# A change to a kernel

A Trainium2 kernel in Tile for eight cores. Each change is traced through the code before it is run; then its result is given, and at the end why.

## The inputs

From the reference program:

~~~python
D_MODEL = 1024
BATCH = 1
SEQ = 1024
DEPTH = 1
CHUNK = 64
N_META = 16
EPS = 1e-6
ATT_HEADS = 8
ATT_KV_HEADS = 2
ATT_HEAD_DIM = 64
WINDOW = 128
WINDOW_CHUNKS = WINDOW // CHUNK
GLA_HEADS = 4
GLA_DK = 64
GLA_DV = 128
GLA_GATE_RANK = 16
GLA_GATE_TEMP = 16.0
D_FF = 2816
ATT_Q = ATT_HEADS * ATT_HEAD_DIM
ATT_KV = ATT_KV_HEADS * ATT_HEAD_DIM
GLA_QK = GLA_HEADS * GLA_DK
GLA_V = GLA_HEADS * GLA_DV
SPLITS = (ATT_Q, ATT_KV, ATT_KV, GLA_QK, GLA_QK, GLA_V, GLA_V, GLA_GATE_RANK, D_MODEL, D_MODEL)
D_IN = ATT_Q + 2 * ATT_KV + 2 * GLA_QK + 2 * GLA_V + GLA_GATE_RANK + 2 * D_MODEL
kernel_name = "hybrid_swa_sink_alibi_gla_macaron_meta"
_drawn_inputs = setup_float32
def setup_float32(seed: int = 0) -> dict:
    key = jax.random.key(0)
    ks = jax.random.split(key, 24)
    f32 = jnp.float32
    def nrm(k, shape, scale):
        return jax.random.normal(k, shape, f32) * scale
    def gain(k, shape):
        return 1.0 + 0.02 * jax.random.normal(k, shape, f32)
    return {
        "x": nrm(ks[0], (BATCH, SEQ, D_MODEL), 1.0),
        "meta_tokens": nrm(ks[1], (N_META, D_MODEL), 1.0),
        "ffn1_norm": gain(ks[2], (DEPTH, D_MODEL)),
        "ffn1_w_gate": nrm(ks[3], (DEPTH, D_MODEL, D_FF), D_MODEL ** -0.5),
        "ffn1_w_up": nrm(ks[4], (DEPTH, D_MODEL, D_FF), D_MODEL ** -0.5),
        "ffn1_w_down": nrm(ks[5], (DEPTH, D_FF, D_MODEL), D_FF ** -0.5),
        "mix_norm": gain(ks[6], (DEPTH, D_MODEL)),
        "w_in": nrm(ks[7], (DEPTH, D_MODEL, D_IN), D_MODEL ** -0.5),
        "gla_gate_w": nrm(ks[8], (DEPTH, GLA_GATE_RANK, GLA_QK), GLA_GATE_RANK ** -0.5),
        "gla_gate_b": nrm(ks[9], (DEPTH, GLA_QK), 0.1),
        "gla_out_norm": gain(ks[10], (DEPTH, GLA_DV)),
        "att_sinks": nrm(ks[11], (DEPTH, ATT_HEADS), 1.0),
        "w_branch_att": nrm(ks[12], (DEPTH, ATT_Q, D_MODEL), ATT_Q ** -0.5),
        "w_branch_gla": nrm(ks[13], (DEPTH, GLA_V, D_MODEL), GLA_V ** -0.5),
        "w_out": nrm(ks[14], (DEPTH, D_MODEL, D_MODEL), D_MODEL ** -0.5),
        "ffn2_norm": gain(ks[15], (DEPTH, D_MODEL)),
        "ffn2_w_gate": nrm(ks[16], (DEPTH, D_MODEL, D_FF), D_MODEL ** -0.5),
        "ffn2_w_up": nrm(ks[17], (DEPTH, D_MODEL, D_FF), D_MODEL ** -0.5),
        "ffn2_w_down": nrm(ks[18], (DEPTH, D_FF, D_MODEL), D_FF ** -0.5),
        "final_norm": gain(ks[19], (D_MODEL,)),
    }
def setup_float32(seed=0):
    import zlib
    import numpy as np
    out = dict(_drawn_inputs(seed))
    spreads = {}
    factors = {'ffn1_norm': 5.711,
     'mix_norm': 4.098,
     'gla_gate_b': 3.993,
     'gla_out_norm': 8.0,
     'att_sinks': 64.0,
     'ffn2_norm': 20.742,
     'final_norm': 8.045}
    for name, (base, spread) in spreads.items():
        noise = np.random.default_rng([zlib.crc32(name.encode()), seed]).standard_normal(out[name].shape)
        drawn = base * np.exp(spread * noise) if base else spread * noise
        out[name] = __import__('jax').numpy.asarray(drawn.astype(out[name].dtype))
    for name, factor in factors.items():
        out[name] = (out[name] * factor).astype(out[name].dtype)
    return out
def setup_inputs():
    return {k: jnp.asarray(v).astype(jnp.bfloat16) for k, v in setup_float32(0).items()}
~~~

## The kernel

This version passes the check below. Parts that the changes do not touch are left out, as marked.

~~~python
import numpy as np
from concourse import bass, mybir
from concourse.libnrt import (
    PhysicalAddress,
    get_dma_mask_from_physical,
    logical_to_physical_core_id,
)
F32 = mybir.dt.float32
BF16 = mybir.dt.bfloat16
AF = mybir.ActivationFunctionType
ALU = mybir.AluOpType
ET = mybir.EngineType
EPS = 1e-6
NEG = -1.0e30
DEPTH = 3
def input_shard_spec():
    return {
        "x": (None, ("core_a", "core_b"), None),
        "ffn1_w_gate": (None, None, "hbm"),
        "ffn1_w_up": (None, None, "hbm"),
        "ffn1_w_down": (None, "hbm", None),
        "ffn2_w_gate": (None, None, "hbm"),
        "ffn2_w_up": (None, None, "hbm"),
        "ffn2_w_down": (None, "hbm", None),
    }
def _target(arm, rank):
    lg = arm.logical - arm.logical % 8 + rank
    ph = logical_to_physical_core_id(lg, arm.node_id_4, trn_type="TRN2")
    pa = PhysicalAddress.from_phys(ph)
    return pa, get_dma_mask_from_physical(arm.pa.phys, ph)
def _mask_between(arm, src, dst):
    base = arm.logical - arm.logical % 8
    s = logical_to_physical_core_id(base + src, arm.node_id_4, trn_type="TRN2")
    d = logical_to_physical_core_id(base + dst, arm.node_id_4, trn_type="TRN2")
    return get_dma_mask_from_physical(s, d)
def _bits(mask):
    return bin(mask).count("1")
def kernel(tc, ins, outs):
    nc = tc.nc
    out = outs[0]
    PE, ACT, DVE, POOL, SP = nc.tensor, nc.scalar, nc.vector, nc.gpsimd, nc.sync
# ... lines 42 to 64 left out
    with pool_w as W, pool_a as A, pool_p as P, tc.manual_schedule():
        def sb(shape, dt, tag, bufs=1):
            return A.tile(shape, dt, tag=tag, name=tag, bufs=bufs)
        def ps():
            return P.tile([128, 512], F32, tag="mm", name="mm", bufs=6)
        def pt():
            return P.tile([128, 8, 128], BF16, tag="tr", name="tr", bufs=2)
        bulk = []
        def after(inst, other):
            tc.add_manual_dep(
                inst, other.name,
                mybir.DependencyInfo(mybir.DependencyClass.Sync, mybir.DependencyReason.DATA), reason="pace the weight stream",
            )
        marks = {}
        def wload(dst, src, depth=DEPTH):
            d = SP.dma_start(out=dst, in_=src)
            if len(bulk) >= depth:
                after(d.ins, bulk[-depth])
            bulk.append(d.ins)
        x = ins["x"]
        wg = W.tile([128, 8, 1408], BF16, tag="wg", name="wg1")
        wu = W.tile([128, 8, 1408], BF16, tag="wu", name="wu1")
        wd = W.tile([128, 11, 1024], BF16, tag="wd", name="wd1")
        def wview(n):
            return tuple(ins[f"ffn{n}_w_{w}"][0].rearrange("(k p) n -> p k n", p=128) for w in ("gate", "up", "down"))
# ... lines 90 to 92 left out
        identt = sb([128, 128], BF16, "ident")
        ident = identt[:]
# ... lines 95 to 102 left out
        POOL.dma_start(out=metai[:], in_=ins["meta_tokens"][:, :])
# ... lines 104 to 108 left out
        caus_t = cstt[:, 544:672]
        reset_t = cstt[:, 672:960]
        blk_t = cstt[:, 960:968]
        def wt(shape, tag, name):
            return W.tile(shape, BF16, tag=tag, name=name)
        sect = ((1792, 2320), (512, 1280), (1280, 1792), (0, 512), (2320, 3344), (3344, 4368))
        wis = [wt([128, 8, b - a], "wi%d" % i, "wi%d" % i) for i, (a, b) in enumerate(sect)]
        def wi(k, c0, c1):
            for t, (a, b) in zip(wis, sect):
                if a <= c0 and c1 <= b:
                    return t[:, k, c0 - a : c1 - a]
            raise ValueError((c0, c1))
# ... lines 121 to 147 left out
        def extra(t, a, k):
            return t[:, 8192 + a : 8192 + a + k * 128].rearrange("p (k n) -> p k n", k=k)
        gts = extra(mo, 0, 16)
        att = extra(mo, 2048, 4)
        ya = extra(mo, 2560, 4)
        pT = extra(mb, 0, 16).rearrange("p (s h) n -> p s h n", s=2)
        yb = extra(mb, 2048, 4)
        og = extra(mb, 2560, 4)
# ... lines 156 to 190 left out
        with cc_guard as cc:
            sem = list(cc.sems)
            def pair_send(pieces):
                for arm in tc.SwitchCoreId([ET.Pool], n=256):
                    me = arm.logical % 8
                    pa, mask_ = _target(arm, me ^ 1)
                    for dst, src, s in pieces:
                        cc.remote_dma(dst, src, remote_sem=s, pid=pa.pnc, routing_id=pa.rid, dma_engine_mask=mask_)
                for dst, src, s in pieces:
                    cc.wait_inc(s, 16, acquire=[dst])
            def ring_send(dst, src, s):
                for arm in tc.SwitchCoreId([ET.Pool], n=256):
                    me = arm.logical % 8
                    pa, mask_ = _target(arm, (me + 1) % 8)
                    cc.remote_dma(dst, src, remote_sem=s, pid=pa.pnc, routing_id=pa.rid, dma_engine_mask=mask_)
                    cc.wait_inc(s, _bits(_mask_between(arm, (me + 7) % 8, me)), acquire=[dst])
# ... lines 207 to 214 left out
            def powrs(dst, src, n, width):
                t = sb(list(src.shape), F32, "powt", bufs=2)
                POOL.tensor_scalar(out=t[:], in0=src, scalar1=1.0 / n, scalar2=EPS, op0=ALU.mult, op1=ALU.add)
                POOL.tensor_tensor(out=dst, in0=t[:], in1=mhalf[0 : src.shape[0], 0:width], op=ALU.pow)
# ... lines 219 to 221 left out
            def bcast(dst, col, n):
                dg = sb([128, 128], F32, "diag", bufs=2)
                DVE.tensor_scalar(out=dg[0:n, 0:n], in0=ident[0:n, 0:n], scalar1=col, scalar2=None, op0=ALU.mult)
                PE.matmul(dst, ones_f[0:n, :], dg[0:n, 0:n], start=True, stop=True)
# ... lines 226 to 229 left out
            def bc(col, n):
                return col.unsqueeze(2).to_broadcast([128, 4, n])
            px = [pt(), pt()]
            pxm = P.tile([128, 8, 128], BF16, tag="mm", name="pxm", bufs=6)
            ptv = P.tile([128, 8, 128], BF16, tag="mm", name="ptv", bufs=6)
# ... lines 235 to 251 left out
            hT = sb([128, 11, 272], BF16, "hT")
            def ffn_mm(p, wgu, i, f, rhs_of, c0, c1):
                for k in range(8):
                    PE.matmul(p[:, c0:c1], wgu(i, k, f), rhs_of(k), start=(k == 0), stop=(k == 7))
            def ffn_act(pg, pu, n, r, hdst):
                tg = sb([128, 272], F32, "sc", bufs=3)
                DVE.tensor_tensor(out=tg[:, 0:n], in0=pg[:, 0:n], in1=r, op=ALU.mult)
                sg = sb([128, 272], BF16, "sg", bufs=2)
                ACT.activation(out=sg[:, 0:n], in_=tg[:, 0:n], func=AF.Silu)
                su = sb([128, 272], BF16, "su", bufs=2)
                DVE.scalar_tensor_tensor(out=su[:, 0:n], in0=pu[:, 0:n], scalar=0.5, in1=r, op0=ALU.mult, op1=ALU.mult)
                DVE.tensor_tensor(out=hdst, in0=su[:, 0:n], in1=sg[:, 0:n], op=ALU.mult)
            w1 = lambda i, k, f: (wg, wu)[i][:, k, f * 128 : (f + 1) * 128]
            first = []
            for f in range(11):
# ... lines 267 to 272 left out
                if f == 1:
                    p_ = P.tile([128, 512], F32, tag="tr", name="trf", bufs=2)
# ... lines 275 to 277 left out
                    rb1 = sb([128, 272], F32, "kcat")
# ... lines 279 to 317 left out
            def pst():
                return P.tile([128, 512], F32, tag="tr", name="trf", bufs=2)
            def sumsq(sq, n):
                p_ = pst()
                for k in range(8):
                    PE.matmul(p_[:, 0:1], sq[:, k, 0:128], ones_b[:, 0:1], start=(k == 0), stop=(k == 7))
                if n > 128:
                    for k in range(8):
                        PE.matmul(p_[0 : n - 128, 1:2], sq[:, k, 128:n], ones_b[:, 0:1], start=(k == 0), stop=(k == 7))
                return p_
            def rstd_cols(p_, n):
                w = 2 if n > 128 else 1
                c = sb([128, 2], F32, "ncol", bufs=2)
                POOL.memset(c[:], 1.0)
                DVE.tensor_copy(out=c[:, 0:1], in_=p_[:, 0:1])
                if n > 128:
                    DVE.tensor_copy(out=c[0 : n - 128, 1:2], in_=p_[0 : n - 128, 1:2])
                powrs(c[:, 0:w], c[:, 0:w], 1024, w)
                return c
            def rstd_rows(c, n):
                p_ = pst()
                bcast(p_[:, 0:128], c[:, 0:1], 128)
                if n > 128:
                    bcast(p_[:, 128:n], c[0 : n - 128, 1:2], n - 128)
                return p_
            def proj_fm(dst, cols, n0, n1):
                for k in range(8):
                    PE.matmul(dst, cols(k), u[:, k, n0:n1], start=(k == 0), stop=(k == 7))
            def proj_tm(dst, c0, c1, t0, t1):
                for k in range(8):
                    PE.matmul(dst, u[:, k, t0:t1], wi(k, c0, c1), start=(k == 0), stop=(k == 7))
            def wcols(c0, c1):
                return lambda k: wi(k, c0, c1)
            pga = ps()
# ... lines 352 to 366 left out
            def rbx(k, n=128):
                return rb[:, 0:n].unsqueeze(1).to_broadcast([128, k, n])
            paq = [ps(), ps()]
            def aq_mm(i):
                for j in range(2):
                    proj_fm(paq[i][:, j * 128 : j * 128 + 128], wcols(i * 256 + j * 128, i * 256 + j * 128 + 128), 0, 128)
            aq_mm(0)
            DVE.tensor_tensor(out=glow[0:16, :], in0=pga[0:16, 0:144], in1=rb[0:16, :], op=ALU.mult)
            kcat = sb([128, 2, 272], BF16, "kcat")
# ... lines 376 to 387 left out
            def aq_out(i):
                DVE.scalar_tensor_tensor(
                    out=aq[:, 2 * i : 2 * i + 2, :], in0=paq[i][:, 0:256].rearrange("p (a n) -> p a n", a=2), scalar=0.125, in1=rbx(2),
                    op0=ALU.mult, op1=ALU.mult,
                )
            aq_out(0)
            pgv = ps()
            proj_tm(pgv[:, 0:512], 1280, 1792, 0, 128)
            aq_mm(1)
            az = sb([128, 2, 144], F32, "az")
            ACT.activation(out=az[:], in_=pzv, func=AF.Abs)
            ACT.activation(out=az[:], in_=az[:], func=AF.Exp, scale=-1.0)
            ACT.activation(out=az[:], in_=az[:], func=AF.Ln, bias=1.0)
            um = sb([128, 8, 16], BF16, "um")
            DVE.tensor_tensor(out=um[:], in0=u[:, :, 128:144], in1=rb[:, 128:144].unsqueeze(1).to_broadcast([128, 8, 16]), op=ALU.mult)
            umr = sb([128, 8, 8, 16], BF16, "t10")
            ACT.activation(func=AF.Copy, out=umr[:], in_=um[:].unsqueeze(2).to_broadcast([128, 8, 8, 16]))
            gv = sb([128, 512], BF16, "gv")
            ACT.activation(out=gv[:], in_=pgv[:], func=AF.Copy, scale=rc)
            pma = ps()
            for k in range(8):
                PE.matmul(
                    pma[:, 0:128], umr[:, k].rearrange("p h m -> p (h m)"), wi(k, 640, 768), start=(k == 0), stop=(k == 7),
                )
            DVE.scalar_tensor_tensor(out=az[:], in0=pzv, scalar=0.0, in1=az[:], op0=ALU.min, op1=ALU.subtract)
            cb = sb([128, 2, 144], F32, "cb")
            DVE.tensor_tensor_scan(
                out=cb[:].rearrange("p b n -> p (b n)"), data0=reset_t, data1=az[:].rearrange("p b n -> p (b n)"),
                initial=0.0, op0=ALU.mult, op1=ALU.add,
            )
            eb = sb([128, 2, 128], F32, "eb")
            enb = sb([128, 2, 144], F32, "az")
            ed = sb([128, 2, 144], F32, "ed")
            cb4 = cb[:, :, 0:128].rearrange("p b (c n) -> p b c n", c=2)
            ed4 = ed[:, :, 0:128].rearrange("p b (c n) -> p b c n", c=2)
            DVE.tensor_tensor(out=ed4, in0=cb4[:, :, :, 63:64].to_broadcast([128, 2, 2, 64]), in1=cb4, op=ALU.subtract)
            DVE.tensor_tensor(out=ed[:, :, 128:144], in0=cb[:, :, 143:144].to_broadcast([128, 2, 16]), in1=cb[:, :, 128:144], op=ALU.subtract)
            ACT.activation(out=ed[:], in_=ed[:], func=AF.Exp, scale=1.0 / 16)
            ACT.activation(out=eb[:], in_=cb[:, :, 0:128], func=AF.Exp, scale=1.0 / 16)
            def kcat_own(g):
                for t in range(2):
                    DVE.tensor_tensor(
                        out=kcat[t * 64 : t * 64 + 64, g, 128:272], in0=pk[g * 64 : g * 64 + 64, 0:144],
                        in1=rb[g * 64 : g * 64 + 64, :], op=ALU.mult,
                    )
            kcat_own(0)
            bsum = sb([128, 2], F32, "bsum")
            DVE.tensor_tensor(out=bsum[:], in0=cb[:, :, 63], in1=cb[:, :, 127], op=ALU.add)
            DVE.tensor_copy(out=mine[:, 256:258], in_=bsum[:])
            kd = sb([128, 2, 144], BF16, "kd")
# ... lines 438 to 440 left out
            aq_out(1)
            ACT.activation(out=enb[:, :, 0:128], in_=cb[:, :, 0:128], func=AF.Exp, scale=-1.0 / 16)
            mavr = sb([128, 128], BF16, "mavr")
            ACT.activation(out=mavr[:], in_=pma[:, 0:128], func=AF.Copy)
            ACT.preload_act_table_set("exp_and_others")
            for g in range(2):
                for t in range(2):
                    POOL.tensor_copy(out=kcat[t * 64 : t * 64 + 64, g, 0:128], in_=kvp[g * 64 : g * 64 + 64, 0:128])
            ebr = sb([128, 2, 128], F32, "ed")
            POOL.tensor_tensor(out=ebr[:], in0=eb[:], in1=rbx(2), op=ALU.mult)
            ke = sb([128, 2, 128], BF16, "ke")
            POOL.tensor_tensor(out=ke[:], in0=gk[:, :, 0:128], in1=enb[:, :, 0:128], op=ALU.mult)
            mavm = sb([128, 8, 64], BF16, "t8")
            POOL.tensor_tensor(
                out=mavm[:].rearrange("p (g j) v -> p g j v", g=2),
                in0=mavr[:].rearrange("p (g v) -> p g v", g=2).unsqueeze(2).to_broadcast([128, 2, 4, 64]),
                in1=blk_t.rearrange("p (g j) -> p g j", g=2).unsqueeze(3).to_broadcast([128, 2, 4, 64]), op=ALU.mult,
            )
            p_ = pt()
            for b in range(2):
                PE.transpose(p_[:, b, :], kd[:, b, 0:128], ident)
            for b in range(2):
                PE.transpose(p_[0:16, 2 + b, :], kd[:, b, 128:144], ident)
            kdt = sb([128, 4, 128], BF16, "zb")
            DVE.tensor_copy(out=kdt[:, 0:2, :], in_=p_[:, 0:2, :])
            pgq = ps()
            def gq_mm(b):
                proj_fm(pgq[:, b * 128 : (b + 1) * 128], wcols(768 + b * 128, 896 + b * 128), 0, 128)
# ... lines 469 to 471 left out
            esk = sb([128, 8], F32, "esk")
            rsm = sb([128, 8], F32, "rsm")
            pb = sb([128, 8, 272], BF16, "t3")
            def score_mm(h):
                rows = slice((h % 2) * 64, (h % 2) * 64 + 64)
                p_ = ps()
                PE.matmul(p_[:, 0:272], aq[rows, h // 2, :], kcat[rows, h // 4, :], start=True, stop=True)
                return p_
            def score_out(h, p_):
                sc = sb([128, 272], F32, "sc", bufs=3)
                DVE.tensor_tensor_reduce(
                    out=sc[:], in0=p_[:, 0:272], in1=bias[:, h, :], scale=-1.0, scalar=nsink[:, h : h + 1],
                    op0=ALU.add, op1=ALU.min, accum_out=nmx[:, h : h + 1],
                )
                ACT.activation(out=pb[:, h, :], in_=sc[:], func=AF.Exp, scale=-1.0, bias=nmx[:, h : h + 1], accum_out=sm_[:, h : h + 1])
            kv0 = sb([128, 2, 128], F32, "kv0")
            sm = sb([128, 2, 128], F32, "sm")
            pk0, pk1 = ps(), ps()
            for b in range(2):
                PE.matmul(pk0[:, b * 256 : (b + 1) * 256], kdt[0:64, b, :], gv[0:64, b * 256 : (b + 1) * 256], start=True, stop=True)
                PE.matmul(pk1[:, b * 256 : (b + 1) * 256], kdt[64:128, b, :], gv[64:128, b * 256 : (b + 1) * 256], start=True, stop=True)
            gq_mm(1)
            ps0 = score_mm(0)
            ps1 = score_mm(1)
            def diag(p, h):
                v = p[:, 0:512].rearrange("p (b w) -> p b w", b=2)
                return v[h * 64 : (h + 1) * 64, :, h * 128 : (h + 1) * 128]
            for h in range(2):
                ACT.activation(out=kv0[h * 64 : (h + 1) * 64], in_=diag(pk0, h), func=AF.Copy)
            for b in range(2):
                for h in range(2):
                    rows = slice(h * 64, (h + 1) * 64)
                    gate_i = DVE.scalar_tensor_tensor(
                        out=mine[rows, b * 128 : 128 + b * 128], in0=kv0[rows, b, :], scalar=eb[rows, b, 127:128],
                        in1=pk1[rows, b * 256 + h * 128 : b * 256 + (h + 1) * 128], op0=ALU.mult, op1=ALU.add,
                    )
            cc.remote_dma_broadcast_einops(every[:], mine[:], remote_sem=sem[2], repeat="R p f -> S p R f")
            cc.wait_inc(sem[2], 16, acquire=[every[:]])
            after(bulk[marks["wb"]], gate_i.ins)
            score_out(0, ps0)
            qe = sb([128, 2, 128], BF16, "qe")
            DVE.scalar_tensor_tensor(out=qe[:], in0=pgq[:, 0:256].rearrange("p (b n) -> p b n", b=2), scalar=0.125, in1=ebr[:], op0=ALU.mult, op1=ALU.mult)
            score_out(1, ps1)
            DVE.tensor_copy(out=kdt[0:16, 2:4, :], in_=p_[0:16, 2:4, :])
            mgv = sb([16, 512], BF16, "t2")
            pmv = ps()
            for k in range(8):
                PE.matmul(pmv[0:16, :], um[:, k, :], wi(k, 1280, 1792), start=(k == 0), stop=(k == 7))
            ACT.activation(out=mgv[:], in_=pmv[0:16, :], func=AF.Copy)
            for h in (2, 3, 4, 5):
                score_out(h, score_mm(h))
            rch = sb([128, 1], F32, "rch")
            POOL.tensor_scalar(out=rch[:], in0=rc, scalar1=0.5, scalar2=None, op0=ALU.mult)
            pgr = ps()
            proj_tm(pgr[:, 0:512], 1792, 2304, 0, 128)
            sgr = sb([128, 512], BF16, "sgr")
            tgr = sb([128, 512], BF16, "t1")
            ps6, ps7 = score_mm(6), score_mm(7)
            ACT.activation(out=tgr[:], in_=pgr[:], func=AF.Tanh, scale=rch[:])
            score_out(6, ps6)
            score_out(7, ps7)
            DVE.scalar_tensor_tensor(out=sgr[:], in0=tgr[:], scalar=1.0, in1=pgr[:], op0=ALU.add, op1=ALU.mult)
            pkm = ps()
            for b in range(2):
                PE.matmul(pkm[:, b * 256 : (b + 1) * 256], kdt[0:16, 2 + b, :], mgv[:, b * 256 : (b + 1) * 256], start=True, stop=True)
            pat = []
            for par in range(2):
                p_ = ps()
                rows = slice(par * 64, par * 64 + 64)
                for b in range(2):
                    PE.matmul(p_[:, b * 128 : (b + 1) * 128], ke[rows, b, :], qe[rows, b, :], start=True, stop=True)
                pat.append(p_)
            DVE.tensor_tensor(out=esk[:], in0=nmx[:], in1=nsink[:], op=ALU.subtract)
            ACT.activation(out=esk[:], in_=esk[:], func=AF.Exp)
            for h in range(2):
                ACT.activation(out=sm[h * 64 : (h + 1) * 64], in_=diag(pkm, h), func=AF.Copy)
            DVE.tensor_tensor(out=rsm[:], in0=sm_[:], in1=esk[:], op=ALU.add)
            DVE.reciprocal(out=rsm[:], in_=rsm[:])
            for h in range(8):
                if h in (5, 7):
                    ACT.activation(out=pb[:, h, :], in_=pb[:, h, :], func=AF.Copy, scale=rsm[:, h : h + 1])
                else:
                    (POOL if h == 6 else DVE).tensor_scalar(out=pb[:, h, :], in0=pb[:, h, :], scalar1=rsm[:, h : h + 1], scalar2=None, op0=ALU.mult)
            def gates_mm(q4, p_=None, blocks=range(4)):
                p_ = p_ or ps()
                for i in blocks:
                    c0 = 2320 + (q4 * 4 + i) * 128
                    proj_fm(p_[:, i * 128 : (i + 1) * 128], wcols(c0, c0 + 128), 0, 128)
                return p_
            def gates_out(q4, p_):
                gz = sb([128, 4, 128], BF16, "sc", bufs=3)
                DVE.tensor_tensor(out=gz[:], in0=p_[:].rearrange("p (a n) -> p a n", a=4), in1=rbx(4), op=ALU.mult)
                ACT.activation(out=gts[:, q4 * 4 : q4 * 4 + 4, :], in_=gz[:], func=AF.Tanh, scale=0.5)
            pg0 = gates_mm(0)
            pTm = sb([128, 128], BF16, "pTm")
            pTp = [pt(), pt()]
            pmt = P.tile([128, 8, 128], BF16, tag="mm", name="pmt", bufs=6)
            for s in range(2):
                for h in range(8):
                    PE.transpose(pTp[s][:, h, :], pb[:, h, s * 128 : (s + 1) * 128], ident)
            mc = sb([128, 8, 16], BF16, "um")
            POOL.tensor_copy(out=mc[:], in_=pb[:, :, 256:272])
            PE.transpose(pmt[:, 0, :], mc[:].rearrange("p h m -> p (h m)"), ident)
            ACT.activation(out=pT[:, 0], in_=pTp[0][:], func=AF.Copy)
            DVE.tensor_copy(out=pT[:, 1], in_=pTp[1][:])
            ACT.activation(out=pTm[:], in_=pmt[:, 0, :], func=AF.Copy)
            S = sm
            ball = sb([128, 2, 8], F32, "ball")
            pref = sb([128, 2, 8], F32, "pref")
            wgt = sb([128, 2, 8], F32, "wgt")
            POOL.memset(ball[:], 0.0)
            ebv = every[:, 0:7, 256:260].rearrange("p j c -> p c j")
            wmask = rkt[:, 1:8].unsqueeze(1).to_broadcast([128, 2, 7])
            DVE.tensor_tensor(out=ball[:, :, 1:8], in0=ebv[:, 0:2], in1=ebv[:, 2:4], op=ALU.add)
            DVE.tensor_tensor(out=ball[:, :, 1:8], in0=ball[:, :, 1:8], in1=wmask, op=ALU.mult)
            DVE.tensor_tensor_scan(
                out=pref[:].rearrange("p b j -> p (b j)"), data0=rkt[:, 8:24], data1=ball[:].rearrange("p b j -> p (b j)"),
                initial=0.0, op0=ALU.mult, op1=ALU.add,
            )
            DVE.tensor_tensor(out=wgt[:], in0=pref[:, :, 7:8].to_broadcast([128, 2, 8]), in1=pref[:], op=ALU.subtract)
            ACT.activation(out=wgt[:], in_=wgt[:], func=AF.Exp, scale=1.0 / 16)
            for par in range(2):
                DVE.tensor_tensor(
                    out=att.rearrange("p (b t) n -> p t b n", t=2)[:, par], in0=pat[par][:, 0:256].rearrange("p (b n) -> p b n", b=2),
                    in1=caus_t.unsqueeze(1).to_broadcast([128, 2, 128]), op=ALU.mult,
                )
            gates_out(0, pg0)
            pg1 = gates_mm(1)
            pg2 = gates_mm(2)
            po = ps()
            for g in range(2):
                hs = slice(4 * g, 4 * g + 4)
                o_ = po[g * 64 : g * 64 + 64, :]
                PE.matmul(o_, kvp[:, 128 + g * 64 : 192 + g * 64], pT[:, 0, hs, :].rearrange("p h n -> p (h n)"), start=True, stop=False, skip_group_check=True)
                PE.matmul(o_, kvo[:, 128 + g * 64 : 192 + g * 64], pT[:, 1, hs, :].rearrange("p h n -> p (h n)"), start=False, stop=False, skip_group_check=True)
                for j in range(4):
                    PE.matmul(o_[:, j * 128 : (j + 1) * 128], mavm[:, g * 4 + j, :], pTm[:], start=False, stop=(j == 3), skip_group_check=True)
            DVE.tensor_tensor(out=wgt[:, :, 1:8], in0=wgt[:, :, 1:8], in1=wmask, op=ALU.mult)
            half_eng = (DVE, DVE)
            for b in range(2):
                half_eng[b].tensor_scalar(out=S[:, b, :], in0=S[:, b, :], scalar1=wgt[:, b, 0:1], scalar2=None, op0=ALU.mult)
            for j in range(7):
                for b in range(2):
                    half_eng[b].scalar_tensor_tensor(
                        out=S[:, b, :], in0=every[:, j, b * 128 : (b + 1) * 128], scalar=wgt[:, b, j + 1 : j + 2], in1=S[:, b, :],
                        op0=ALU.mult, op1=ALU.add,
                    )
            gates_out(1, pg1)
            ACT.activation(out=ya.rearrange("p j n -> p (j n)"), in_=po[:], func=AF.Copy)
            for h in range(2):
                rows = slice(h * 64, h * 64 + 64)
                cols = slice(h * 128, h * 128 + 128)
                ACT.activation(out=sbd[rows, 0, :, cols], in_=S[rows, :, :], func=AF.Copy)
                for b in range(2):
                    DVE.scalar_tensor_tensor(
                        out=sbd[rows, 1, b, cols], in0=S[rows, b, :], scalar=eb[rows, b, 63:64], in1=kv0[rows, b, :],
                        op0=ALU.mult, op1=ALU.add,
                    )
            gates_out(2, pg2)
            h1g = sb([128, 8, 128], F32, "t4")
            POOL.tensor_tensor(out=h1g[:], in0=h1[:, :, 0:128], in1=gcol[:, 16:24].unsqueeze(2).to_broadcast([128, 8, 128]), op=ALU.mult)
            mixed = sb([128, 8, 128], BF16, "t10")
            def branch(w, y, half, g0, dst):
                p_ = ps()
                for i in range(4):
                    m = half * 4 + i
                    for k in range(4):
                        PE.matmul(p_[:, i * 128 : (i + 1) * 128], w[:, k, m * 128 : (m + 1) * 128], y[:, k, :], start=(k == 0), stop=(k == 3))
                g_ = gts[:, g0 + half * 4 : g0 + half * 4 + 4, :].rearrange("p a n -> p (a n)")
                DVE.scalar_tensor_tensor(out=dst, in0=g_, scalar=1.0, in1=p_[:], op0=ALU.add, op1=ALU.mult)
            bra = [sb([128, 512], BF16, "kcat"), sb([128, 512], BF16, "az")]
            branch(wba, ya, 0, 0, bra[0][:])
            DVE.scalar_tensor_tensor(
                out=sgr[:].rearrange("p (h v) -> p h v", h=4), in0=sgr[:].rearrange("p (h v) -> p h v", h=4), scalar=rch[:],
                in1=goutt[:].unsqueeze(1).to_broadcast([128, 4, 128]), op0=ALU.mult, op1=ALU.mult,
            )
            gss = sb([128, 4], F32, "gss")
            grs = sb([128, 4], F32, "grs")
            pos = []
            for b in range(2):
                p_ = ps()
                for c in range(2):
                    PE.matmul(p_[c * 64 : (c + 1) * 64, 0:256], qe[:, b, c * 64 : (c + 1) * 64], sbd[:, c, b, :], start=True, stop=False, skip_group_check=True)
                for hh in range(2):
                    h = 2 * b + hh
                    PE.matmul(p_[:, hh * 128 : (hh + 1) * 128], att[:, h, :], gv[:, h * 128 : (h + 1) * 128], start=False, stop=(hh == 1), skip_group_check=True)
                for hh in range(2):
                    junk2 = sb([128, 128], BF16, "su", bufs=2)
                    ACT.activation(out=junk2[:], in_=p_[:, hh * 128 : (hh + 1) * 128], func=AF.Square, accum_out=gss[:, 2 * b + hh : 2 * b + hh + 1])
                pos.append(p_)
            powrs(grs[:], gss[:], 128, 4)
            branch(wba, ya, 1, 0, bra[1][:])
            pg3 = gates_mm(3, None, (0, 1, 2))
            for h in range(4):
                DVE.scalar_tensor_tensor(
                    out=og[:, h, :], in0=pos[h // 2][:, (h % 2) * 128 : (h % 2 + 1) * 128], scalar=grs[:, h : h + 1],
                    in1=sgr[:, h * 128 : (h + 1) * 128], op0=ALU.mult, op1=ALU.mult,
                )
            p_ = pt()
            for h in range(4):
                PE.transpose(p_[:, h, :], og[:, h, :], ident)
            DVE.tensor_copy(out=yb, in_=p_[:, 0:4, :])
            gates_mm(3, pg3, (3,))
            gates_out(3, pg3)
            pB = [ps(), ps()]
            def branch_b(half):
                for i in range(4):
                    m = half * 4 + i
                    for k in range(4):
                        PE.matmul(pB[half][:, i * 128 : (i + 1) * 128], wbg[:, k, m * 128 : (m + 1) * 128], yb[:, k, :], start=(k == 0), stop=(k == 3))
            def mix(half):
                t2 = sb([128, 512], BF16, "t2")
                g_ = gts[:, 8 + half * 4 : 12 + half * 4, :].rearrange("p a n -> p (a n)")
                DVE.scalar_tensor_tensor(out=t2[:], in0=g_, scalar=1.0, in1=pB[half][:], op0=ALU.add, op1=ALU.mult)
                DVE.tensor_tensor(out=mixed[:, half * 4 : half * 4 + 4, :].rearrange("p a n -> p (a n)"), in0=bra[half][:], in1=t2[:], op=ALU.add)
            branch_b(0)
            branch_b(1)
            mix(0)
            mix(1)
            h2b = sb([128, 8, 128], BF16, "t8")
            sq2 = sb([128, 8, 144], BF16, "sq")
            pw = [ps() for i in range(4)] + [pst() for i in range(2)]
            def wo_mm(m, ks):
                for k in ks:
                    PE.matmul(pw[m][:, 0:128], wo[:, k, m * 128 : (m + 1) * 128], mixed[:, k, :], start=(k == 0), stop=(k == 7))
            def h2_out(m):
                DVE.scalar_tensor_tensor(out=h2b[:, m, :], in0=pw[m][:, 0:128], scalar=0.5, in1=h1[:, m, 0:128], op0=ALU.mult, op1=ALU.add)
                ACT.activation(out=sq2[:, m, 0:128], in_=h2b[:, m, :], func=AF.Square)
            for m in range(6):
                wo_mm(m, range(4))
            for m in range(8):
                if m >= 6:
                    pw.append(ps())
                wo_mm(m, range(4, 8) if m < 6 else range(8))
                DVE.scalar_tensor_tensor(out=xg2[:, 0, m, :], in0=pw[m][:, 0:128], scalar=hgc[:, m : m + 1], in1=h1g[:, m, :], op0=ALU.mult, op1=ALU.add)
                if m % 4 == 3:
                    hs = slice(m - 3, m + 1)
                    pair_send([(xg2[:, 1, hs, :], xg2[:, 0, hs, :], sem[3 + m // 4])])
                if m == 5:
# ... lines 711 to 717 left out
            par_ = lambda k: xg2[:, 1, k, :]
            both = lambda k: xg2[:, :, k, :]
            first = []
            for f in range(3):
                pg, pu = ps(), ps()
                for ks in ((range(7), range(7, 8)) if f == 0 else (range(8),)):
                    for i, p_ in enumerate((pg, pu)):
                        for k in ks:
                            PE.matmul(p_[:, 0:128], wf2(i, k, f), own(k), start=(k == 0), stop=(k == 7))
                first.append((pg, pu))
                if f == 0:
                    c2 = rstd_cols(sumsq(sq2, 128), 128)
                if f == 1:
                    p_ = rstd_rows(c2, 128)
                    gate_i = DVE.tensor_copy(out=rb2[:, 0, :], in_=p_[:, 0:128])
                    after(bulk[marks["wd2"]], gate_i.ins)
                    pair_send([(rb2[:, 1, :], rb2[:, 0, :], sem[6])])
        rcv2 = W.tile([128, 2, 512], BF16, tag="wi0", name="rcv2")
        fin = W.tile([128, 8, 1024], BF16, tag="wi5", name="fin")
        POOL.memset(fin[:, 1:8, :], 0.0)
        fsrc = sb([128, 1024], BF16, "t9")
        with tc.collective(replica_groups=[list(range(8))], shared_outs=[rcv2[:], fin[:]], sems=6) as cc:
# ... lines 740 to 742 left out
            for f in range(11):
                if f < 3:
                    pg, pu = first[f]
                    ffn_mm(pg, wf2, 0, f, par_, 128, 256)
                    ffn_mm(pu, wf2, 1, f, par_, 128, 256)
                else:
                    pg, pu = ps(), ps()
                    ffn_mm(pg, wf2, 0, f, both, 0, 256)
                    ffn_mm(pu, wf2, 1, f, both, 0, 256)
                ffn_act(pg, pu, 256, rb2v, hT2[:, f, :])
            snd2 = sb([128, 2, 512], BF16, "t10")
            for n in range(2):
                p_ = ps()
                for f in range(11):
                    PE.matmul(p_[:], hT2[:, f, 128:256], wd2[:, f, n * 512 : (n + 1) * 512], start=(f == 0), stop=(f == 10))
                ACT.activation(out=snd2[:, n, :], in_=p_[:], func=AF.Copy)
            pair_send([(rcv2[:, n, :], snd2[:, n, :], sem[n]) for n in range(2)])
            ACT.preload_act_table_set("sqrt_and_others")
# ... lines 761 to 763 left out
            yrs = sb([128, 1], F32, "yrs")
            junk3 = sb([128, 512], BF16, "t2")
            rcv2f = rcv2[:].rearrange("p n d -> p (n d)")
            for n, (a, b) in enumerate(((0, 512), (512, 896), (896, 1024))):
                w = b - a
                p_ = ps()
                for f in range(11):
                    PE.matmul(p_[:, 0:w], hT2[:, f, 0:128], wd2[:, f, a:b], start=(f == 0), stop=False, skip_group_check=True)
                for i in range(w // 128):
                    PE.matmul(p_[:, i * 128 : (i + 1) * 128], h2b[:, a // 128 + i, :], ident, start=False, stop=False, skip_group_check=True)
                PE.matmul(p_[:, 0:w], ident, rcv2f[:, a:b], start=False, stop=True, skip_group_check=True)
                ACT.activation(out=junk3[:, 0:w], in_=p_[:, 0:w], func=AF.Square, accum_out=yss[:, n : n + 1])
                if n < 2:
                    DVE.tensor_tensor(out=yg[:, a:b], in0=p_[:, 0:w], in1=gft[:, a:b], op=ALU.mult)
                    DVE.tensor_scalar(
                        out=yb_[:, n : n + 1], in0=yss[:, n : n + 1], scalar1=1.0 / 1024, scalar2=yb_[:, 0:1] if n else EPS, op0=ALU.mult, op1=ALU.add,
                    )
            ACT.activation(out=yrs[:], in_=yss[:, 2:3], func=AF.Sqrt, scale=1.0 / 1024, bias=yb_[:, 1:2])
            DVE.reciprocal(out=yrs[:], in_=yrs[:])
            order = (0, 2, 1, 3)
            for c in order:
                cs = slice(c * 256, c * 256 + 256)
                if c < 2:
                    ACT.activation(out=fsrc[:, cs], in_=yg[:, cs], func=AF.Copy, scale=yrs[:])
                elif c == 2:
                    DVE.tensor_scalar(out=fsrc[:, cs], in0=yg[:, cs], scalar1=yrs[:], scalar2=None, op0=ALU.mult)
                else:
                    DVE.tensor_scalar(out=fsrc[:, 768:896], in0=yg[:, 768:896], scalar1=yrs[:], scalar2=None, op0=ALU.mult)
                    DVE.scalar_tensor_tensor(out=fsrc[:, 896:1024], in0=p_[:, 0:128], scalar=yrs[:], in1=gft[:, 896:1024], op0=ALU.mult, op1=ALU.mult)
            for arm in tc.SwitchCoreId([ET.Pool], n=256):
                me = arm.logical % 8
                for c in order:
                    cs = slice(c * 256, c * 256 + 256)
                    if me == 0:
                        cc.wait_inc(sem[2 + c], sum(_bits(_mask_between(arm, r, 0)) for r in range(1, 8)), acquire=[fin[:, 1:8, cs]])
                    else:
                        pa, mask_ = _target(arm, 0)
                        cc.remote_dma(fin[:, me, cs], fsrc[:, cs], remote_sem=sem[2 + c], pid=pa.pnc, routing_id=pa.rid, dma_engine_mask=mask_)
            SP.dma_start(out=out[0, 0:128, :], in_=fsrc[:])
            for c in order:
                cs = slice(c * 256, c * 256 + 256)
                SP.dma_start(out=out[0, 128:1024, cs].rearrange("(r p) d -> p r d", p=128), in_=fin[:, 1:8, cs])
~~~

## The check

Each version is built for the chip and then run in the instruction-level simulator with its race detector on. The run must end, and the outputs must be finite and agree with the reference within bounds. A version can fail by a data race, a semaphore race, a deadlock, NaN or inf, wrong values, a read of memory that it has not written, or a refusal by the build. The simulator fills memory that was never written with NaN and refuses most reads of bytes that still belong to an earlier tile. Tile gives a tile its slot at its first write; tiles of one tag take their slots in the order in which the code first writes them, while other ready work may be reordered; a deadlock over slots is found when the kernel is built. The race detector takes semaphore waits and drains, with what follows from them, as order. Queue order serves between TensorE's matmuls and transposes, except in the row-tile case below; on another engine it does not order a compute instruction's write after an earlier compute instruction's read, whatever the distance. It also counts as data races, when nothing orders them, two engines on one PSUM bank and 32-partition quadrant, reads included; two matmuls from different row tiles of one tiling mode into one bank and quadrant; and two Pool instructions in which different Q7 cores both read or both write the same 16 partitions, the cores being counted from each operand's start partition. A wait on an engine's compute instruction covers its earlier compute instructions. Most reads of SBUF or PSUM bytes last written under another tensor's name are refused, padding included.

## Change 1, to the kernel above

~~~diff
--- before.py
+++ after.py
@@ -523,24 +523,25 @@
             rch = sb([128, 1], F32, "rch")
             POOL.tensor_scalar(out=rch[:], in0=rc, scalar1=0.5, scalar2=None, op0=ALU.mult)
             pgr = ps()
-            proj_tm(pgr[:, 0:512], 1792, 2304, 0, 128)
+            for k in range(4):
+                PE.matmul(pgr[:], u[:, k, 0:128], wi(k, 1792, 2304), start=(k == 0), stop=False, skip_group_check=True)
+            ps6, ps7 = score_mm(6), score_mm(7)
+            for k in range(4, 8):
+                PE.matmul(pgr[:], u[:, k, 0:128], wi(k, 1792, 2304), start=False, stop=(k == 7), skip_group_check=True)
             sgr = sb([128, 512], BF16, "sgr")
             tgr = sb([128, 512], BF16, "t1")
-            ps6, ps7 = score_mm(6), score_mm(7)
-            ACT.activation(out=tgr[:], in_=pgr[:], func=AF.Tanh, scale=rch[:])
             score_out(6, ps6)
             score_out(7, ps7)
-            DVE.scalar_tensor_tensor(out=sgr[:], in0=tgr[:], scalar=1.0, in1=pgr[:], op0=ALU.add, op1=ALU.mult)
+            ACT.activation(out=tgr[:], in_=pgr[:], func=AF.Tanh, scale=rch[:])
             pkm = ps()
             for b in range(2):
                 PE.matmul(pkm[:, b * 256 : (b + 1) * 256], kdt[0:16, 2 + b, :], mgv[:, b * 256 : (b + 1) * 256], start=True, stop=True)
-            pat = []
+            pat = ps()
             for par in range(2):
-                p_ = ps()
                 rows = slice(par * 64, par * 64 + 64)
                 for b in range(2):
-                    PE.matmul(p_[:, b * 128 : (b + 1) * 128], ke[rows, b, :], qe[rows, b, :], start=True, stop=True)
-                pat.append(p_)
+                    c0 = par * 256 + b * 128
+                    PE.matmul(pat[:, c0 : c0 + 128], ke[rows, b, :], qe[rows, b, :], start=True, stop=True, skip_group_check=True)
             DVE.tensor_tensor(out=esk[:], in0=nmx[:], in1=nsink[:], op=ALU.subtract)
             ACT.activation(out=esk[:], in_=esk[:], func=AF.Exp)
             for h in range(2):
@@ -551,7 +552,7 @@
                 if h in (5, 7):
                     ACT.activation(out=pb[:, h, :], in_=pb[:, h, :], func=AF.Copy, scale=rsm[:, h : h + 1])
                 else:
-                    (POOL if h == 6 else DVE).tensor_scalar(out=pb[:, h, :], in0=pb[:, h, :], scalar1=rsm[:, h : h + 1], scalar2=None, op0=ALU.mult)
+                    DVE.tensor_scalar(out=pb[:, h, :], in0=pb[:, h, :], scalar1=rsm[:, h : h + 1], scalar2=None, op0=ALU.mult)
             def gates_mm(q4, p_=None, blocks=range(4)):
                 p_ = p_ or ps()
                 for i in blocks:
@@ -565,16 +566,12 @@
             pg0 = gates_mm(0)
             pTm = sb([128, 128], BF16, "pTm")
             pTp = [pt(), pt()]
-            pmt = P.tile([128, 8, 128], BF16, tag="mm", name="pmt", bufs=6)
             for s in range(2):
                 for h in range(8):
                     PE.transpose(pTp[s][:, h, :], pb[:, h, s * 128 : (s + 1) * 128], ident)
             mc = sb([128, 8, 16], BF16, "um")
             POOL.tensor_copy(out=mc[:], in_=pb[:, :, 256:272])
-            PE.transpose(pmt[:, 0, :], mc[:].rearrange("p h m -> p (h m)"), ident)
             ACT.activation(out=pT[:, 0], in_=pTp[0][:], func=AF.Copy)
-            DVE.tensor_copy(out=pT[:, 1], in_=pTp[1][:])
-            ACT.activation(out=pTm[:], in_=pmt[:, 0, :], func=AF.Copy)
             S = sm
             ball = sb([128, 2, 8], F32, "ball")
             pref = sb([128, 2, 8], F32, "pref")
@@ -583,20 +580,30 @@
             ebv = every[:, 0:7, 256:260].rearrange("p j c -> p c j")
             wmask = rkt[:, 1:8].unsqueeze(1).to_broadcast([128, 2, 7])
             DVE.tensor_tensor(out=ball[:, :, 1:8], in0=ebv[:, 0:2], in1=ebv[:, 2:4], op=ALU.add)
+            for par in (0,):
+                DVE.tensor_tensor(
+                    out=att.rearrange("p (b t) n -> p t b n", t=2)[:, par], in0=pat[:, par * 256 : par * 256 + 256].rearrange("p (b n) -> p b n", b=2),
+                    in1=caus_t.unsqueeze(1).to_broadcast([128, 2, 128]), op=ALU.mult,
+                )
             DVE.tensor_tensor(out=ball[:, :, 1:8], in0=ball[:, :, 1:8], in1=wmask, op=ALU.mult)
             DVE.tensor_tensor_scan(
                 out=pref[:].rearrange("p b j -> p (b j)"), data0=rkt[:, 8:24], data1=ball[:].rearrange("p b j -> p (b j)"),
                 initial=0.0, op0=ALU.mult, op1=ALU.add,
             )
+            for par in (1,):
+                DVE.tensor_tensor(
+                    out=att.rearrange("p (b t) n -> p t b n", t=2)[:, par], in0=pat[:, par * 256 : par * 256 + 256].rearrange("p (b n) -> p b n", b=2),
+                    in1=caus_t.unsqueeze(1).to_broadcast([128, 2, 128]), op=ALU.mult,
+                )
             DVE.tensor_tensor(out=wgt[:], in0=pref[:, :, 7:8].to_broadcast([128, 2, 8]), in1=pref[:], op=ALU.subtract)
             ACT.activation(out=wgt[:], in_=wgt[:], func=AF.Exp, scale=1.0 / 16)
-            for par in range(2):
-                DVE.tensor_tensor(
-                    out=att.rearrange("p (b t) n -> p t b n", t=2)[:, par], in0=pat[par][:, 0:256].rearrange("p (b n) -> p b n", b=2),
-                    in1=caus_t.unsqueeze(1).to_broadcast([128, 2, 128]), op=ALU.mult,
-                )
+            ACT.activation(out=pT[:, 1], in_=pTp[1][:], func=AF.Copy)
+            DVE.scalar_tensor_tensor(out=sgr[:], in0=tgr[:], scalar=1.0, in1=pgr[:], op0=ALU.add, op1=ALU.mult)
             gates_out(0, pg0)
             pg1 = gates_mm(1)
+            pmt = pt()
+            PE.transpose(pmt[:, 0, :], mc[:].rearrange("p h m -> p (h m)"), ident)
+            ACT.activation(out=pTm[:], in_=pmt[:, 0, :], func=AF.Copy)
             pg2 = gates_mm(2)
             po = ps()
             for g in range(2):
@@ -606,6 +613,8 @@
                 PE.matmul(o_, kvo[:, 128 + g * 64 : 192 + g * 64], pT[:, 1, hs, :].rearrange("p h n -> p (h n)"), start=False, stop=False, skip_group_check=True)
                 for j in range(4):
                     PE.matmul(o_[:, j * 128 : (j + 1) * 128], mavm[:, g * 4 + j, :], pTm[:], start=False, stop=(j == 3), skip_group_check=True)
+            pg3 = gates_mm(3, None, (0,))
+            ACT.activation(out=ya.rearrange("p j n -> p (j n)"), in_=po[:], func=AF.Copy)
             DVE.tensor_tensor(out=wgt[:, :, 1:8], in0=wgt[:, :, 1:8], in1=wmask, op=ALU.mult)
             half_eng = (DVE, DVE)
             for b in range(2):
@@ -616,8 +625,6 @@
                         out=S[:, b, :], in0=every[:, j, b * 128 : (b + 1) * 128], scalar=wgt[:, b, j + 1 : j + 2], in1=S[:, b, :],
                         op0=ALU.mult, op1=ALU.add,
                     )
-            gates_out(1, pg1)
-            ACT.activation(out=ya.rearrange("p j n -> p (j n)"), in_=po[:], func=AF.Copy)
             for h in range(2):
                 rows = slice(h * 64, h * 64 + 64)
                 cols = slice(h * 128, h * 128 + 128)
@@ -627,6 +634,7 @@
                         out=sbd[rows, 1, b, cols], in0=S[rows, b, :], scalar=eb[rows, b, 63:64], in1=kv0[rows, b, :],
                         op0=ALU.mult, op1=ALU.add,
                     )
+            gates_out(1, pg1)
             gates_out(2, pg2)
             h1g = sb([128, 8, 128], F32, "t4")
             POOL.tensor_tensor(out=h1g[:], in0=h1[:, :, 0:128], in1=gcol[:, 16:24].unsqueeze(2).to_broadcast([128, 8, 128]), op=ALU.mult)
@@ -639,7 +647,7 @@
                         PE.matmul(p_[:, i * 128 : (i + 1) * 128], w[:, k, m * 128 : (m + 1) * 128], y[:, k, :], start=(k == 0), stop=(k == 3))
                 g_ = gts[:, g0 + half * 4 : g0 + half * 4 + 4, :].rearrange("p a n -> p (a n)")
                 DVE.scalar_tensor_tensor(out=dst, in0=g_, scalar=1.0, in1=p_[:], op0=ALU.add, op1=ALU.mult)
-            bra = [sb([128, 512], BF16, "kcat"), sb([128, 512], BF16, "az")]
+            bra = [sb([128, 512], BF16, "kcat"), sb([128, 512], BF16, "t1")]
             branch(wba, ya, 0, 0, bra[0][:])
             DVE.scalar_tensor_tensor(
                 out=sgr[:].rearrange("p (h v) -> p h v", h=4), in0=sgr[:].rearrange("p (h v) -> p h v", h=4), scalar=rch[:],
@@ -660,18 +668,19 @@
                     ACT.activation(out=junk2[:], in_=p_[:, hh * 128 : (hh + 1) * 128], func=AF.Square, accum_out=gss[:, 2 * b + hh : 2 * b + hh + 1])
                 pos.append(p_)
             powrs(grs[:], gss[:], 128, 4)
+            for h in range(4):
+                DVE.tensor_tensor(
+                    out=og[:, h, :], in0=pos[h // 2][:, (h % 2) * 128 : (h % 2 + 1) * 128], in1=sgr[:, h * 128 : (h + 1) * 128], op=ALU.mult,
+                )
             branch(wba, ya, 1, 0, bra[1][:])
-            pg3 = gates_mm(3, None, (0, 1, 2))
+            gates_mm(3, pg3, (1, 2, 3))
+            dgo = sb([128, 4, 128], BF16, "az")
             for h in range(4):
-                DVE.scalar_tensor_tensor(
-                    out=og[:, h, :], in0=pos[h // 2][:, (h % 2) * 128 : (h % 2 + 1) * 128], scalar=grs[:, h : h + 1],
-                    in1=sgr[:, h * 128 : (h + 1) * 128], op0=ALU.mult, op1=ALU.mult,
-                )
-            p_ = pt()
+                DVE.tensor_scalar(out=dgo[:, h, :], in0=ident, scalar1=grs[:, h : h + 1], scalar2=None, op0=ALU.mult)
+            p_ = pst()
             for h in range(4):
-                PE.transpose(p_[:, h, :], og[:, h, :], ident)
-            DVE.tensor_copy(out=yb, in_=p_[:, 0:4, :])
-            gates_mm(3, pg3, (3,))
+                PE.matmul(p_[:, h * 128 : (h + 1) * 128], og[:, h, :], dgo[:, h, :], start=True, stop=True)
+            DVE.tensor_copy(out=yb, in_=p_[:].rearrange("p (h n) -> p h n", h=4))
             gates_out(3, pg3)
             pB = [ps(), ps()]
             def branch_b(half):
@@ -679,15 +688,16 @@
                     m = half * 4 + i
                     for k in range(4):
                         PE.matmul(pB[half][:, i * 128 : (i + 1) * 128], wbg[:, k, m * 128 : (m + 1) * 128], yb[:, k, :], start=(k == 0), stop=(k == 3))
-            def mix(half):
-                t2 = sb([128, 512], BF16, "t2")
-                g_ = gts[:, 8 + half * 4 : 12 + half * 4, :].rearrange("p a n -> p (a n)")
-                DVE.scalar_tensor_tensor(out=t2[:], in0=g_, scalar=1.0, in1=pB[half][:], op0=ALU.add, op1=ALU.mult)
-                DVE.tensor_tensor(out=mixed[:, half * 4 : half * 4 + 4, :].rearrange("p a n -> p (a n)"), in0=bra[half][:], in1=t2[:], op=ALU.add)
+            def mix(qr):
+                t2 = sb([128, 256], BF16, "sg", bufs=2)
+                g_ = gts[:, 8 + qr * 2 : 10 + qr * 2, :].rearrange("p a n -> p (a n)")
+                cs = slice(qr % 2 * 256, qr % 2 * 256 + 256)
+                DVE.scalar_tensor_tensor(out=t2[:], in0=g_, scalar=1.0, in1=pB[qr // 2][:, cs], op0=ALU.add, op1=ALU.mult)
+                DVE.tensor_tensor(out=mixed[:, qr * 2 : qr * 2 + 2, :].rearrange("p a n -> p (a n)"), in0=bra[qr // 2][:, cs], in1=t2[:], op=ALU.add)
             branch_b(0)
             branch_b(1)
-            mix(0)
-            mix(1)
+            for qr in range(4):
+                mix(qr)
             h2b = sb([128, 8, 128], BF16, "t8")
             sq2 = sb([128, 8, 144], BF16, "sq")
             pw = [ps() for i in range(4)] + [pst() for i in range(2)]
@@ -697,8 +707,9 @@
             def h2_out(m):
                 DVE.scalar_tensor_tensor(out=h2b[:, m, :], in0=pw[m][:, 0:128], scalar=0.5, in1=h1[:, m, 0:128], op0=ALU.mult, op1=ALU.add)
                 ACT.activation(out=sq2[:, m, 0:128], in_=h2b[:, m, :], func=AF.Square)
-            for m in range(6):
-                wo_mm(m, range(4))
+            for ks in (range(2), range(2, 4)):
+                for m in range(6):
+                    wo_mm(m, ks)
             for m in range(8):
                 if m >= 6:
                     pw.append(ps())
@@ -724,10 +735,10 @@
                     for i, p_ in enumerate((pg, pu)):
                         for k in ks:
                             PE.matmul(p_[:, 0:128], wf2(i, k, f), own(k), start=(k == 0), stop=(k == 7))
+                        if f == 1 and i == 0:
+                            c2 = rstd_cols(sumsq(sq2, 128), 128)
                 first.append((pg, pu))
-                if f == 0:
-                    c2 = rstd_cols(sumsq(sq2, 128), 128)
-                if f == 1:
+                if f == 2:
                     p_ = rstd_rows(c2, 128)
                     gate_i = DVE.tensor_copy(out=rb2[:, 0, :], in_=p_[:, 0:128])
                     after(bulk[marks["wd2"]], gate_i.ins)
~~~

### Trace

1. The hunks in order.
   - Hunk 1: `pgr` (tag `mm`) is accumulated as k 0-3, then `score_mm(6)` and `score_mm(7)`, then k 4-7. Tanh follows `score_out(7, ps7)`. `pat` goes from two `mm` tiles to one, with `c0 = par * 256 + b * 128`.
   - Hunk 2: head 6 of `pb` is scaled on DVE.
   - Hunk 3: `pmt` leaves tag `mm`, and the `pT[:, 1]` copy leaves DVE.
   - Hunk 4: the two `att` products are spread among the `ball`/`pref` work. The `pT[:, 1]` copy goes to ACT, the `sgr` product moves down, and `pmt` is taken from `pt()` after `pg1`.
   - Hunks 5-7: `pg3` block 0 is issued after `po`, the `ya` copy is earlier, and `gates_out(1, pg1)` is later.
   - Hunk 8: `bra[1]` takes tag `t1`.
   - Hunk 9: `og` loses `grs`. `dgo` (tag `az`) is a diagonal, and matmuls into a `pst()` replace the transposes.
   - Hunks 10-11: `mix` works in quarters with `t2` on tag `sg`, and `wo_mm` starts in pairs of k.
   - Hunk 12: `sumsq` moves into f == 1, and `rstd_rows` with its send moves to f == 2.

2. Is the split `pgr` group broken by the score matmuls? k = 0 has `start=True`; k = 1..6 have neither flag; k = 7 has `stop=True`. Between k = 3 and k = 4, `score_mm` writes `ps6` and `ps7`, which are separate tiles of one bank each. The Trainium skill's PSUM page confines a `first_mm` clear to the bank written, so the bits of `pgr` survive. All eight `pgr` matmuls use 128 rows. This closes.

3. `pat`. `pat = ps()` is `[128, 512]` fp32, 2 KiB, one bank.
   - par = 0: `rows` is 0:64, b = 0 writes columns 0:128 and b = 1 writes 128:256.
   - par = 1: `rows` is 64:128, b = 0 writes columns 256:384 and b = 1 writes 384:512.
   Each matmul writes all 128 partitions, hence all four quadrants. The columns are disjoint, every group is a single matmul, and `start=True` clears bits without touching data. The values in the bank would therefore be right if the writes were serial.

4. Are the writes serial? `ke[rows, b, :]` and `qe[rows, b, :]` are K = 64 operands. Starting at partition 0 they sit in the row tile at row 0; starting at partition 64, in the row tile at row 64. Both are 64 rows by 128 columns, so the tiling mode is the same. The Trainium skill's TensorE page takes the row position from where the operands start in SBUF, and says tiles in distinct row groups run concurrently. Its PSUM page says different row tiles may not access the same bank at once, that the ISA does not restrict it, and that it raises a collision at 4 or more fp32 columns per matmul. These have 128 columns.

5. Does anything order the par = 0, b = 1 matmul before the par = 1, b = 0 matmul? They are neighbours on the PE queue. `ke` comes from Pool and `qe` from DVE; any waits on those are met before or at the first matmuls and concern the producers, not the preceding PE write. No other engine touches `pat` between the two, so there is no round trip through a semaphore. Tile gives two TensorE instructions queue order only, and the check excepts row tiles from queue order. `skip_group_check=True` concerns accumulation groups and adds no wait. The old code had `p_ = ps()` inside the par loop, which kept the two row tiles in separate banks. The pair is a bank conflict on every schedule.

6. Does the same pattern occur elsewhere? `score_mm` alternates rows 0:64 and 64:128, but with a fresh `ps()` per head. `kdt[0:64]` writes `pk0` and `kdt[64:128]` writes `pk1`. The `qe[:, b, c * 64 ...]` matmuls use 128 rows and split the output partitions, which are column tiles. Only `pat` puts both row tiles in one bank.

7. Can the tag `mm` slots deadlock? First writes run pgr, ps6, ps7, pkm, pat, pg0, then pg1. `pgr` is last read by the `sgr` product on DVE. Ahead of it on DVE stand the `pb` scalings, `ball`, `pref`, `wgt` and both `att` products, needing `every`, `pat` and SBUF data; none needs `pg1`. Further on come pg2, po, pg3, branch, pos 0, pos 1, branch, pB 0 and pB 1. The slot of `pg3` is freed by `gates_out(3, pg3)`, which precedes `branch_b`; that of `pg1` is freed by `gates_out(1, pg1)`, written before the first `branch`. No cycle appears.

8. Tag `tr`: pTp 0, pTp 1, `pmt`, the `yb` tile, pw 4, pw 5. `pmt` waits on the ACT copy of `pTp[0]`, whose transposes precede `pg1` on PE. The `yb` tile waits on the ACT copy of `pTp[1]`. pw 4 and pw 5 wait on `pTm` and the `yb` copy. All releases are earlier in program order.

9. `pb` head 6 on DVE: `mc` on Pool and the transposes read `pb` after it through tracked dependencies. `tgr` is now read by the moved `sgr` product before `bra[1]` reuses tag `t1`, and `bra[1]` is first written by the later branch, so that closes.

10. Is `dgo` right? `dgo[:, h, :]` is `ident` scaled per row by `grs`, 1024 bytes per partition against the 1152 of `az`. The matmul gives `og.T @ diag(grs)`, each token column times its `grs`, equal to the old scaled transpose apart from bf16 rounding. K = 128, so one row tile. `yb` is read from an fp32 bank fully written by h = 0..3.

11. `mix(qr)`: qr = 0 writes `mixed` rows 0:2 from `pB[0]` columns 0:256; qr = 1 takes 256:512; qr = 3 writes rows 6:8 from `pB[1]`. `t2` at 512 bytes fits tag `sg` (544). `wo_mm` visits k 0,1, then 2,3, then 4..7, with start at k = 0 and stop at k = 7 in each bank of its own.

12. `c2` is assigned at f = 1, i = 0 and read at f = 2, so it exists. The send on `sem[6]` still happens once. The load behind `marks["wd2"]` now waits on f = 2; the order of the `wf2` loads lies in left-out lines, so it carries no finding.

13. Weighing: the slot movements, the diagonal scaling and the reordered groups close. The shared `pat` bank does not: two 64-row tiles of one mode write the same bank and quadrants back to back with only queue order, before any doubtful later part. The forecast is a data race reported at the `pat` matmuls.

Verdict before the run: it fails with a data race (chance of passing: 4 in 100).

### Result

The version failed with a data race.

~~~text
concourse.bass_interp.WorkerRaceCondition: Worker process crashed during simulation: 1 (exit code 1), 4 (exit code 1), 7 (exit code 1), 8 (exit code 1)
Worker 1 raised bass_rust.PsumBankConflict: PSUM bank conflict (core 0): PE WRITE(mm_2144) and the earlier PE WRITE(mm_2144) both use PSUM bank 5, partitions 0-31, and nothing orders them: the earlier instruction is PE instruction #1075 and engine PE is only synchronized with PE instructions through #1045. PSUM collision: two Tensor Engine matmuls from different row tiles (stationary operands at SBUF partitions 0 and 64, tiling mode 64x128) write the same PSUM bank quadrant (partitions 0-127 and 0-127) without ordering. The PE array runs different row tiles of one tiling mode concurrently; on  [cut]
Prior Instruction I-2146 :  PE Matmult out=[dt.float32@mm_2144_set+128:[[512, 128], [1, 128]]] in=[dt.bfloat16@qe_2080_set+128:[[256, 64], [1, 128]], dt.bfloat16@ke_2024_set+128:[[256, 64], [1, 128]]] start_tensor_calc=True stop_tensor_calc=True tile_size=(64, 128) tile_position=(0, 0) ldweights=False  layer=timed_kernel
Current Instruction I-2147 :  PE Matmult out=[dt.float32@mm_2144_set+256:[[512, 128], [1, 128]]] in=[dt.bfloat16@qe_2080_set+16384:[[256, 64], [1, 128]], dt.bfloat16@ke_2024_set+16384:[[256, 64], [1, 128]]] start_tensor_calc=True stop_tensor_calc=True tile_size=(64, 128) tile_position=(64, 0) ldweights=False  layer=timed_kernel
Prior Instruction Traceback:
File "kernel.py", line 544, in kernel
PE.matmul(pat[:, c0 : c0 + 128], ke[rows, b, :], qe[rows, b, :], start=True, stop=True, skip_group_check=True)
Current Instruction Traceback:
File "kernel.py", line 544, in tile_own_727
~~~

## Trying a fix

Step 5 found it: I-2146 wrote columns 128:256 at `tile_position=(0, 0)`, I-2147 columns 256:384 at (64, 0), both in bank 5. PE #1075 lies beyond #1045. Each row tile gets its own bank, and the `sgr` product moves ahead of `pg0`.

~~~diff
--- before.py
+++ after.py
@@ -537,10 +537,9 @@
             for b in range(2):
                 PE.matmul(pkm[:, b * 256 : (b + 1) * 256], kdt[0:16, 2 + b, :], mgv[:, b * 256 : (b + 1) * 256], start=True, stop=True)
-            pat = ps()
+            pat = [ps(), ps()]
             for par in range(2):
                 rows = slice(par * 64, par * 64 + 64)
                 for b in range(2):
-                    c0 = par * 256 + b * 128
-                    PE.matmul(pat[:, c0 : c0 + 128], ke[rows, b, :], qe[rows, b, :], start=True, stop=True, skip_group_check=True)
+                    PE.matmul(pat[par][:, b * 128 : (b + 1) * 128], ke[rows, b, :], qe[rows, b, :], start=True, stop=True)
             DVE.tensor_tensor(out=esk[:], in0=nmx[:], in1=nsink[:], op=ALU.subtract)
             ACT.activation(out=esk[:], in_=esk[:], func=AF.Exp)
@@ -564,4 +563,5 @@
                 DVE.tensor_tensor(out=gz[:], in0=p_[:].rearrange("p (a n) -> p a n", a=4), in1=rbx(4), op=ALU.mult)
                 ACT.activation(out=gts[:, q4 * 4 : q4 * 4 + 4, :], in_=gz[:], func=AF.Tanh, scale=0.5)
+            DVE.scalar_tensor_tensor(out=sgr[:], in0=tgr[:], scalar=1.0, in1=pgr[:], op0=ALU.add, op1=ALU.mult)
             pg0 = gates_mm(0)
             pTm = sb([128, 128], BF16, "pTm")
@@ -583,5 +583,5 @@
             for par in (0,):
                 DVE.tensor_tensor(
-                    out=att.rearrange("p (b t) n -> p t b n", t=2)[:, par], in0=pat[:, par * 256 : par * 256 + 256].rearrange("p (b n) -> p b n", b=2),
+                    out=att.rearrange("p (b t) n -> p t b n", t=2)[:, par], in0=pat[par][:, 0:256].rearrange("p (b n) -> p b n", b=2),
                     in1=caus_t.unsqueeze(1).to_broadcast([128, 2, 128]), op=ALU.mult,
                 )
@@ -593,5 +593,5 @@
             for par in (1,):
                 DVE.tensor_tensor(
-                    out=att.rearrange("p (b t) n -> p t b n", t=2)[:, par], in0=pat[:, par * 256 : par * 256 + 256].rearrange("p (b n) -> p b n", b=2),
+                    out=att.rearrange("p (b t) n -> p t b n", t=2)[:, par], in0=pat[par][:, 0:256].rearrange("p (b n) -> p b n", b=2),
                     in1=caus_t.unsqueeze(1).to_broadcast([128, 2, 128]), op=ALU.mult,
                 )
@@ -599,5 +599,4 @@
             ACT.activation(out=wgt[:], in_=wgt[:], func=AF.Exp, scale=1.0 / 16)
             ACT.activation(out=pT[:, 1], in_=pTp[1][:], func=AF.Copy)
-            DVE.scalar_tensor_tensor(out=sgr[:], in0=tgr[:], scalar=1.0, in1=pgr[:], op0=ALU.add, op1=ALU.mult)
             gates_out(0, pg0)
             pg1 = gates_mm(1)
~~~

The two row tiles write separate banks. Tag `mm` gains one tile: `pgr`, `ps6`, `ps7`, `pkm` and both `pat` tiles fill six slots, and `pg0` reuses one read beforehand. Later reuses, down to `pB` and `pw`, also follow their last reads in program order. The main risk is the later gate of the `wd2` load, whose place among the weight loads is left out. It weighs less than the closed conflict. Chance of passing: 82 in 100.

The patched version passed the check.

The run confirms that separate banks cure the fault and that the slots of tag `mm` fit; the patched version was not run on a chip. It gives up the single `pat` tile and the later place of the `sgr` product. Separate banks are one cure, not the only one: a real wait between the writes of the two row tiles would also order them in one bank. The `wd2` gate passed too, though the forecast left its place among the loads to left-out lines. That the move of `sgr` was needed is not proven, since no run tested that hunk alone.

## Why change 1 failed

The deciding rule is on the Trainium skill's PSUM page: two TensorE writes from different row tiles may not use one bank and quadrant at the same time, and software has to keep them apart. Disjoint columns and queue order do not. Before the change, `p_ = ps()` inside the par loop gave each row tile its own bank.

The fault is real on a chip: the PSUM page measured error 1004 for such writes at 4 or more columns, and these have 128.

The trace in hindsight. The forecast was right, by the real cause. Steps 4 and 5 decided it, and they hold. Step 7 counts the `mm` slots for one `pat` tile. The patched version has two, so it does not test that list as written.

The patched version keeps the other reordered parts except the later place of `sgr`, which supports steps 2, 6 and 8 to 12. Step 12 left the order of the `wf2` loads to left-out lines, and the passing run shows no deadlock from the later gate.

To carry over. When a change merges PSUM tiles written by matmuls whose operands start at different SBUF partitions, check whether those are different row tiles of one tiling mode. Disjoint columns and PE queue order alone do not make it safe for them to write one bank and quadrant; they need separate banks or quadrants, or a wait or an explicit drain between the writes.
